# Vector-engine schedule in the chunked linear-attention stage: preparation of the backward direction's scaled queries and keys

A Trainium2 kernel in raw Bass, reviewed for correctness before it was run.

## The reference

~~~python
import jax, jax.numpy as jnp
from jax import lax
import numpy as np
D_MODEL = 1024
BATCH = 1
SEQ = 1024
DEPTH = 1
EPS = 1e-6
CONV_WIDTH = 3
D_CONV = D_MODEL
GLA_HEADS = 4
GLA_DK = D_MODEL // 2
GLA_DV = D_MODEL
GLA_HEAD_DK = GLA_DK // GLA_HEADS
GLA_HEAD_DV = GLA_DV // GLA_HEADS
GLA_LOWRANK = 16
GLA_TAU = 16.0
GLA_CHUNK = 64
PEER_HEADS = 8
PEER_NKEYS = 128
PEER_EXPERTS = PEER_NKEYS ** 2
PEER_TOPK = 16
PEER_QDIM = 256
PEER_TOK_BLOCK = 128
IN_SIZES = (D_CONV, D_CONV, D_CONV,
            GLA_DK, GLA_DK, GLA_DV, GLA_DV,
            GLA_LOWRANK, GLA_LOWRANK,
            D_MODEL, D_MODEL)
IN_SPLITS = tuple(int(s) for s in np.cumsum(IN_SIZES)[:-1])
W_IN_COLS = int(sum(IN_SIZES))
kernel_name = 'hybrid_shortconv_gla_peer_encoder_block'
def _rmsnorm(x, g):
    xf = x.astype(jnp.float32)
    xf = xf * lax.rsqrt(jnp.mean(xf * xf, axis=-1, keepdims=True) + EPS)
    return (xf * g.astype(jnp.float32)).astype(x.dtype)
def _centred_depthwise_conv(u, w, b):
    pad = CONV_WIDTH // 2
    T = u.shape[1]
    up = jnp.pad(u, ((0, 0), (pad, pad), (0, 0)))
    y = b
    for j in range(CONV_WIDTH):
        y = y + up[:, j:j + T] * w[j]
    return y
def _gla_one_direction(q, k, v, log_a):
    Bsz, T, H, dk = q.shape
    dv = v.shape[-1]
    n = T // GLA_CHUNK
    f32 = jnp.float32
    def chunks(t):
        return t.astype(f32).reshape(Bsz, n, GLA_CHUNK, H, t.shape[-1])
    q, k, v, la = chunks(q), chunks(k), chunks(v), chunks(log_a)
    b = jnp.cumsum(la, axis=2)
    b_last = b[:, :, -1]
    b_ref = b[:, :, GLA_CHUNK // 2][:, :, None]
    q_in = q * jnp.exp(b - b_ref)
    k_in = k * jnp.exp(b_ref - b)
    mask = jnp.tril(jnp.ones((GLA_CHUNK, GLA_CHUNK), dtype=bool))
    scores = jnp.einsum('bnihd,bnjhd->bnhij', q_in, k_in)
    scores = jnp.where(mask, scores, 0.0)
    o_intra = jnp.einsum('bnhij,bnjhe->bnihe', scores, v)
    k_to_end = k * jnp.exp(b_last[:, :, None] - b)
    u = jnp.einsum('bnjhd,bnjhe->bnhde', k_to_end, v)
    decay = jnp.exp(b_last)
    def step(S, inp):
        dec, uc = inp
        return dec[..., None] * S + uc, S
    S0 = jnp.zeros((Bsz, H, dk, dv), f32)
    _, S_prev = lax.scan(step, S0, (jnp.moveaxis(decay, 1, 0), jnp.moveaxis(u, 1, 0)))
    S_prev = jnp.moveaxis(S_prev, 0, 1)
    o_inter = jnp.einsum('bnihd,bnhde->bnihe', q * jnp.exp(b), S_prev)
    return (o_intra + o_inter).reshape(Bsz, T, H, dv)
def _bidirectional_gla(q, k, v, la_f, la_b):
    o_f = _gla_one_direction(q, k, v, la_f)
    def flip(t):
        return jnp.flip(t, axis=1)
    o_b = flip(_gla_one_direction(flip(q), flip(k), flip(v), flip(la_b)))
    return o_f + o_b
def _mixer(xn, w_in, conv_w, conv_b, wa_proj, decay_up_f, decay_bias_f, decay_up_b,
           decay_bias_b, gla_norm_g, wb_proj, gate_bias, w_out):
    Bsz, T, _ = xn.shape
    h = xn @ w_in
    xa, ba, ca, q, k, v, r, zf, zb, ga, gb = jnp.split(h, IN_SPLITS, axis=-1)
    ya = ba * _centred_depthwise_conv(ca * xa, conv_w, conv_b)
    out_a = ya @ wa_proj
    def heads(t, d):
        return t.reshape(Bsz, T, GLA_HEADS, d)
    qh = heads(q, GLA_HEAD_DK) * (GLA_HEAD_DK ** -0.5)
    kh = heads(k, GLA_HEAD_DK)
    vh = heads(v, GLA_HEAD_DV)
    la_f = jax.nn.log_sigmoid((zf @ decay_up_f + decay_bias_f).astype(jnp.float32)) / GLA_TAU
    la_b = jax.nn.log_sigmoid((zb @ decay_up_b + decay_bias_b).astype(jnp.float32)) / GLA_TAU
    o = _bidirectional_gla(qh, kh, vh, heads(la_f, GLA_HEAD_DK), heads(la_b, GLA_HEAD_DK))
    o = _rmsnorm(o, gla_norm_g.reshape(GLA_HEADS, GLA_HEAD_DV))
    o = o.reshape(Bsz, T, GLA_DV).astype(xn.dtype) * jax.nn.silu(r)
    out_b = o @ wb_proj
    gate_a = jax.nn.sigmoid(ga + gate_bias[0])
    gate_b = jax.nn.sigmoid(gb + gate_bias[1])
    return (gate_a * out_a + gate_b * out_b) @ w_out
def _peer(xn, wq, keys, u_tab, v_tab):
    Bsz, T, D = xn.shape
    BT = Bsz * T
    xt = xn.reshape(BT, D)
    q = (xt @ wq).reshape(BT, PEER_HEADS, 2, PEER_QDIM // 2)
    s = jnp.einsum('thpd,hpkd->thpk', q, keys).astype(jnp.float32)
    top_s, top_i = lax.top_k(s, PEER_TOPK)
    cand = (top_s[:, :, 0, :, None] + top_s[:, :, 1, None, :]).reshape(BT, PEER_HEADS, PEER_TOPK * PEER_TOPK)
    best_s, best_c = lax.top_k(cand, PEER_TOPK)
    i1 = jnp.take_along_axis(top_i[:, :, 0], best_c // PEER_TOPK, axis=-1)
    i2 = jnp.take_along_axis(top_i[:, :, 1], best_c % PEER_TOPK, axis=-1)
    experts = (i1 * PEER_NKEYS + i2).reshape(BT, PEER_HEADS * PEER_TOPK)
    gates = jax.nn.softmax(best_s, axis=-1).reshape(BT, PEER_HEADS * PEER_TOPK).astype(xn.dtype)
    nb = BT // PEER_TOK_BLOCK
    def block(args):
        xb, eb, gbk = args
        hidden = jax.nn.gelu(jnp.einsum('td,tkd->tk', xb, u_tab[eb]), approximate=False)
        return jnp.einsum('tk,tkd->td', gbk * hidden, v_tab[eb])
    out = lax.map(block, (xt.reshape(nb, PEER_TOK_BLOCK, D),
                          experts.reshape(nb, PEER_TOK_BLOCK, -1),
                          gates.reshape(nb, PEER_TOK_BLOCK, -1)))
    return out.reshape(Bsz, T, D)
def setup_inputs(seed: int = 0) -> dict:
    key = jax.random.key(seed)
    ks = jax.random.split(key, 24)
    def nrm(k, shape, scale):
        return jax.random.normal(k, shape, jnp.float32) * scale
    L = DEPTH
    return {
        'x': nrm(ks[0], (BATCH, SEQ, D_MODEL), 1.0),
        'norm1_g': 1.0 + nrm(ks[1], (L, D_MODEL), 0.02),
        'w_in': nrm(ks[2], (L, D_MODEL, W_IN_COLS), D_MODEL ** -0.5),
        'conv_w': nrm(ks[3], (L, CONV_WIDTH, D_CONV), CONV_WIDTH ** -0.5),
        'conv_b': nrm(ks[4], (L, D_CONV), 0.01),
        'wa_proj': nrm(ks[5], (L, D_CONV, D_MODEL), D_CONV ** -0.5),
        'decay_up_f': nrm(ks[6], (L, GLA_LOWRANK, GLA_DK), GLA_LOWRANK ** -0.5),
        'decay_bias_f': 1.0 + nrm(ks[7], (L, GLA_DK), 0.5),
        'decay_up_b': nrm(ks[8], (L, GLA_LOWRANK, GLA_DK), GLA_LOWRANK ** -0.5),
        'decay_bias_b': 1.0 + nrm(ks[9], (L, GLA_DK), 0.5),
        'gla_norm_g': 1.0 + nrm(ks[10], (L, GLA_DV), 0.02),
        'wb_proj': nrm(ks[11], (L, GLA_DV, D_MODEL), GLA_DV ** -0.5),
        'gate_bias': nrm(ks[12], (L, 2, D_MODEL), 0.01),
        'w_out': nrm(ks[13], (L, D_MODEL, D_MODEL), D_MODEL ** -0.5),
        'norm2_g': 1.0 + nrm(ks[14], (L, D_MODEL), 0.02),
        'peer_wq': nrm(ks[15], (L, D_MODEL, PEER_HEADS * PEER_QDIM), D_MODEL ** -0.5),
        'peer_keys': nrm(ks[16], (L, PEER_HEADS, 2, PEER_NKEYS, PEER_QDIM // 2), (PEER_QDIM // 2) ** -0.5),
        'peer_u': nrm(ks[17], (L, PEER_EXPERTS, D_MODEL), D_MODEL ** -0.5),
        'peer_v': nrm(ks[18], (L, PEER_EXPERTS, D_MODEL), (PEER_HEADS * PEER_TOPK) ** -0.5),
        'final_norm_g': 1.0 + nrm(ks[19], (D_MODEL,), 0.02),
    }
def reference(x, norm1_g, w_in, conv_w, conv_b, wa_proj, decay_up_f, decay_bias_f,
              decay_up_b, decay_bias_b, gla_norm_g, wb_proj, gate_bias, w_out, norm2_g,
              peer_wq, peer_keys, peer_u, peer_v, final_norm_g):
    for l in range(DEPTH):
        xn = _rmsnorm(x, norm1_g[l])
        x = x + _mixer(xn, w_in[l], conv_w[l], conv_b[l], wa_proj[l], decay_up_f[l],
                       decay_bias_f[l], decay_up_b[l], decay_bias_b[l], gla_norm_g[l],
                       wb_proj[l], gate_bias[l], w_out[l])
        xn = _rmsnorm(x, norm2_g[l])
        x = x + _peer(xn, peer_wq[l], peer_keys[l], peer_u[l], peer_v[l])
    return _rmsnorm(x, final_norm_g)
_drawn_inputs = setup_inputs
def setup_inputs(seed=0):
    import zlib
    import numpy as np
    out = dict(_drawn_inputs(seed))
    spreads = {}
    factors = {'conv_b': 8.0,
     'decay_up_f': 2.949,
     'decay_up_b': 2.887,
     'gla_norm_g': 8.0,
     'gate_bias': 8.0,
     'norm2_g': 8.0,
     'final_norm_g': 2.839}
    for name, (base, spread) in spreads.items():
        noise = np.random.default_rng([zlib.crc32(name.encode()), seed]).standard_normal(out[name].shape)
        drawn = base * np.exp(spread * noise) if base else spread * noise
        out[name] = __import__('jax').numpy.asarray(drawn.astype(out[name].dtype))
    for name, factor in factors.items():
        out[name] = (out[name] * factor).astype(out[name].dtype)
    return out
~~~

## The kernel before

This version passed the check below.

Parts that the change does not touch are left out, as marked.

~~~python
import numpy as np
import concourse.bass as bass
from concourse import mybir
from contextlib import ExitStack
F32 = mybir.dt.float32
F32R = mybir.dt.float32r
U32 = mybir.dt.uint32
ALU = mybir.AluOpType
ACT = mybir.ActivationFunctionType
AX = mybir.AxisListType
P = 128
T = 1024
D = 1024
NB = T // P
NC = D // P
HALF = 512
NH = 4
DK = 128
DV = 256
NE = DV // P
CH = 64
NCH = T // CH
RANK = 16
TAU = 16.0
EPS = 1e-6
PH = 8
NKEYS = 128
TOPK = 16
SLOTS = PH * TOPK
RING = 8
DB = 5
DT = DB * P
GROUP = 4
NEG = -3.4e38
S_Z, S_KQ, S_V, S_R, S_BG, S_CONV, S_AG = 0, 1, 9, 17, 25, 41, 65
class Semaphores:
    def __init__(self, nc):
        self.nc, self.taken = nc, []
    def __call__(self, name):
        self.taken.append(self.nc.alloc_semaphore(name))
# ... lines 41 to 47 left out
class Weights:
    def __init__(self, ctx, nc, sem, tag):
        self.raw = ctx.enter_context(nc.sbuf_tensor(f"w_raw_{tag}", [P, 2, NC, P], F32))
        self.hi = ctx.enter_context(nc.sbuf_tensor(f"w_hi_{tag}", [P, 2, NC, P], F32R))
        self.lo = ctx.enter_context(nc.sbuf_tensor(f"w_lo_{tag}", [P, 2, NC, P], F32R))
# ... lines 53 to 64 left out
def split_chunk(nc, pool, C, w, s, n, loaded16):
# ... lines 66 to 68 left out
    pool.wait_ge(w.high, n + 1)
    nc.gpsimd.tensor_tensor(w.lo[:, s], w.raw[:, s], w.hi[:, s].bitcast(F32), ALU.subtract).then_inc(w.split, 1)
def split_weights(nc, pool, C, w, count):
    for s in range(2):
# ... lines 73 to 77 left out
def project(nc, w, s, act_hi, act_lo, out):
    last = None
    for k in range(NC):
        for part, act, flag in ((w.hi, act_hi, 0), (w.hi, act_lo, 1), (w.lo, act_hi, 2)):
            for t in range(2):
                last = nc.tensor.matmul(out[:, t], part[:, s, k], half_of(act, t)[:, k],
                                        start=(k == 0 and flag == 0), stop=(k == NC - 1 and flag == 2))
    return last
def half_of(act, t):
    return act[t] if isinstance(act, tuple) else act[:, :, t * HALF:(t + 1) * HALF]
def norm_first(nc, A, C, xn_hi, xn_lo):
    with ExitStack() as ctx:
        sb = lambda n, s, d=F32: ctx.enter_context(nc.sbuf_tensor(n, s, d))
# ... lines 91 to 96 left out
        ps = ctx.enter_context(nc.psum_tensor("n1_ps", [P, 2, 2, HALF], F32))
# ... lines 98 to 102 left out
        with nc.Block() as block:
# ... lines 104 to 140 left out
            def _(dve):
# ... lines 142 to 146 left out
                for c in range(NC):
                    dve.wait_ge(high, c + 1)
                    nc.vector.scalar_tensor_tensor(out=xn_lo[:, c], in0=ps[:, c % 2].rearrange("p a b -> p (a b)"), scalar=C.norm1_g(c),
                                                   in1=xn_hi[:, c].bitcast(F32), op0=ALU.mult, op1=ALU.subtract).then_inc(low, 1)
            @block.tensor
            def _(pe):
# ... lines 153 to 161 left out
def gla_inputs(nc, A, C, xn_hi, xn_lo, qk, v, bcum):
    with ExitStack() as ctx:
        sb = lambda n, s, d=F32: ctx.enter_context(nc.sbuf_tensor(n, s, d))
# ... lines 165 to 169 left out
        ps = ctx.enter_context(nc.psum_tensor("gi_ps", [P, 4, 2, HALF], F32))
# ... lines 171 to 177 left out
        with nc.Block() as block:
# ... lines 179 to 182 left out
            def _(pool):
                nc.gpsimd.memset(keep[:], 1.0).then_inc(kept, 1)
                pool.wait_ge(kept, 1)
                for d, at in ((0, 0), (1, CH - 1)):
                    nc.gpsimd.memset(keep[:, d].rearrange("p (n c) -> p n c", c=CH)[:, :, at:at + 1], 0.0).then_inc(kept, 1)
                split_weights(nc, pool, C, w, n_qk - 1)
                pool.wait_ge(w.used, n_qk - 2)
# ... lines 190 to 195 left out
            def _(pe):
# ... lines 197 to 213 left out
                with pe.Fori(0, NH) as h:
                    pe.wait_ge(w.split, h * 2 + (n_qk + 2))
                    for b in range(NB):
                        if b % 2 == 0:
                            pe.wait_ge(v_out, h * 4 + b // 2)
                        for k in range(NC):
                            for i, (a, part) in enumerate(((xn_hi, w.hi), (xn_lo, w.hi), (xn_hi, w.lo))):
                                last = nc.tensor.matmul(
                                    ps[:, b // 4, (b // 2) % 2, (b % 2) * DV:(b % 2 + 1) * DV].rearrange("p (a m) -> p a m", a=2),
                                    a[:, k, b * P:(b + 1) * P], part[:, :, k], start=(b % 2 == 0 and k == 0 and i == 0),
                                    stop=(b % 2 == 1 and k == NC - 1 and i == 2), skip_group_check=True)
                        if b % 2:
                            last.then_inc(v_done, 1)
            @block.scalar
            def _(act):
# ... lines 229 to 234 left out
                def key_and_query(h):
                    for s in range(2):
                        act.wait_ge(w.used, h * 2 + (s + 2))
                        C.settle(act, "act")
                        nc.scalar.mul(qk[:, bass.ds(h * 2 + s, 1)].rearrange("p o t -> p (o t)"), ps[:, s].rearrange("p a b -> p (a b)"),
                                      1.0 if s == 0 else DK ** -0.5).then_inc(out_, 1)
                act.sem_inc(out_, 2)
                key_and_query(0)
                act.wait_ge(absed, 2 * NH)
                nc.scalar.activation(soft, soft, ACT.Exp, scale=-1.0).then_inc(exped, 1)
                key_and_query(1)
                act.wait_ge(exped, 1)
                nc.scalar.activation(soft, soft, ACT.Ln, bias=1.0).then_inc(logged, 1)
                with act.Fori(2, NH) as h:
                    key_and_query(h)
                act.wait_ge(summed, 2 * NH)
                def values(h):
                    for g in range(4):
                        act.wait_ge(v_done, h * 4 + (g + 1))
                        C.settle(act, "act")
                        nc.scalar.copy(v[:, bass.ds(h, 1), 2 * g:2 * g + 2].rearrange("p o b e -> p (o b e)"),
                                       ps[:, g // 2, g % 2]).then_inc(v_out, 1)
                with act.Fori(0, NH - 1) as h:
                    values(h)
                    for s in (1, 0):
                        act.wait_ge(w.loaded[s], h * 16 + 16 * ((n_qk + 1) // 2 + (2 if s == 0 else 1)))
                        nc.scalar.copy(w.hi[:, s], w.raw[:, s]).then_inc(v_high, 1)
                values(NH - 1)
            @block.vector
            def _(dve):
                for n in range(2 * NH):
                    d, h = n // NH, n % NH
                    dve.wait_ge(up_done, n + 1)
                    y = ps[:, 2 + n % 2].rearrange("p a b -> p (a b)")
                    nc.vector.tensor_scalar(bcum[:, d, h], y, C.decay_bias(d, h), 0.0, ALU.add, ALU.min).then_inc(up_out, 1)
                dve.wait_ge(logged, 1)
                dve.wait_ge(kept, 3)
                dve.wait_ge(up_out, 2 * NH)
                for n in range(2 * NH):
                    d, h = n // NH, n % NH
                    nc.vector.tensor_tensor(soft[:, d, h], bcum[:, d, h], soft[:, d, h], ALU.subtract).then_inc(clipped, 1)
                    dve.wait_ge(clipped, n + 1)
                    way = slice(None) if d == 0 else slice(None, None, -1)
                    nc.vector.tensor_tensor_scan(out=bcum[:, d, h, way], data0=keep[:, d, way], data1=soft[:, d, h, way],
                                                 initial=0.0, op0=ALU.mult, op1=ALU.add).then_inc(summed, 1)
                with dve.Fori(0, NH - 1) as h:
                    for n, s in enumerate((1, 0)):
                        dve.wait_ge(v_high, h * 2 + (n + 1))
                        nc.vector.tensor_tensor(w.lo[:, s], w.raw[:, s], w.hi[:, s].bitcast(F32), ALU.subtract).then_inc(w.split, 1)
def gla(nc, A, C, qk, v, bcum):
    with ExitStack() as ctx:
        sb = lambda n, s, d=F32: ctx.enter_context(nc.sbuf_tensor(n, s, d))
        sem = ctx.enter_context(Semaphores(nc))
        qki = sb("gl_qk_in", [P, 2, T])
        q_dec = sb("gl_q_dec", [P, T])
        k_end = sb("gl_k_end", [P, T])
        k_tok = sb("gl_k_tok", [P, NB, DK])
        sc = sb("gl_sc", [P, 2, NB, P])
        v_h = sb("gl_v_h", [P, NB, DV])
        state = sb("gl_state", [P, 4, DV])
        dec = sb("gl_dec", [P, 2, NCH])
        o_ps = ctx.enter_context(nc.psum_tensor("gl_o", [P, NE, 2, HALF], F32))
        sc_ps = ctx.enter_context(nc.psum_tensor("gl_sc_ps", [P, 2, 4, P], F32))
        u_ps = ctx.enter_context(nc.psum_tensor("gl_u_ps", [P, 2, HALF], F32))[:, :, 0:DV]
        (d1, d2, ex_q, ex_k, ex_end, ex_dec, ex_last, m_in, m_end, m_dec, v_in, scored, masked, turned, tok, u_done, s_done,
         inter, intra, sq, ssum, rooted, inv, o_out, zeroed) = (sem(f"gl_{n}") for n in (
             "diff", "end_diff", "exp_q", "exp_k", "exp_end", "exp_dec", "exp_last", "in_ready", "end_ready", "dec_ready", "v_copied",
             "scored", "masked", "turned", "tok_ready", "u_done", "state_ready", "inter_done", "intra_done", "squared",
             "sq_summed", "rooted", "inverted", "o_out", "zeroed"))
        def chunked(ap):
            return ap.rearrange("p (n c) -> p n c", c=CH)
        def head(tile, h):
            return tile[:, bass.ds(h, 1)].rearrange("p o t -> p (o t)")
        def sums(d, h):
            return bcum[:, d, bass.ds(h, 1)].rearrange("p o t -> p (o t)")
        def at(d, h, i):
            return chunked(sums(d, h))[:, :, i:i + 1].to_broadcast([P, NCH, CH])
        REF = (CH // 2, CH - 1 - CH // 2)
        LAST = (CH - 1, 0)
        US = NCH - 1
        with nc.Block() as block:
            @block.vector
            def _(dve):
                nc.vector.memset(sc[:], 0.0).then_inc(zeroed, 1)
                dve.wait_ge(zeroed, 1)
                with dve.Fori(0, NH) as h:
                    for d in range(2):
                        n = h * 2 + d
                        dve.wait_ge(scored, n * 2)
                        if d == 0:
                            dve.wait_ge(ssum, h)
                        nc.vector.tensor_tensor(chunked(qki[:, 1]), chunked(sums(d, h)), at(d, h, REF[d]), ALU.subtract).then_inc(d1, 1)
                        dve.wait_ge(ex_q, n + 1)
                        nc.vector.tensor_tensor(qki[:, 1], qki[:, 1], head(qk, h * 2 + 1), ALU.mult).then_inc(m_in, 1)
                        dve.wait_ge(ex_k, n + 1)
                        nc.vector.tensor_tensor(qki[:, 0], qki[:, 0], head(qk, h * 2), ALU.mult).then_inc(m_in, 1)
                        for g in range(2):
                            dve.wait_ge(scored, n * 2 + (g + 1))
                            if g == 0:
                                dve.wait_ge(intra, n)
                            C.settle(dve, "dve")
                            nc.vector.copy_predicated(sc[:, d, 4 * g:4 * g + 4], C.mask[:, d:d + 1].to_broadcast([P, 4, P]).bitcast(U32),
                                                      sc_ps[:, g]).then_inc(masked, 1)
                        dve.wait_ge(ex_last, n + 1)
                        for i in range(US):
                            c = i if d == 0 else NCH - 1 - i
                            dve.wait_ge(u_done, n * US + (i + 1))
                            if i < 4:
                                dve.wait_ge(inter, n * US)
                            else:
                                dve.wait_ge(inter, n * US + (i - 3))
                            if i == 0:
                                nc.vector.tensor_copy(state[:, 0], u_ps[:, 0]).then_inc(s_done, 1)
                            else:
                                dve.wait_ge(s_done, n * US + i)
                                nc.vector.scalar_tensor_tensor(out=state[:, i % 4], in0=state[:, (i - 1) % 4], scalar=dec[:, d, c:c + 1],
                                                               in1=u_ps[:, i % 2], op0=ALU.mult, op1=ALU.add).then_inc(s_done, 1)
                    dve.wait_ge(rooted, h + 1)
                    nc.vector.reciprocal(k_end[:], k_end[:]).then_inc(inv, 1)
                    dve.wait_ge(inv, h + 1)
                    dve.wait_ge(m_dec, h * 2 + 2)
                    dve.wait_ge(m_end, h * 2 + 2)
                    for e in range(NE):
                        nc.vector.tensor_tensor(head(qk, h * 2 + e), o_ps[:, e].rearrange("p a b -> p (a b)"), k_end[:], ALU.mult).then_inc(o_out, 1)
            @block.gpsimd
            def _(pool):
                with pool.Fori(0, NH) as h:
                    pool.wait_ge(inter, h * (2 * US))
                    C.settle(pool, "pool")
                    nc.gpsimd.tensor_copy(v_h[:], v[:, bass.ds(h, 1)].rearrange("p o b e -> p (o b) e")).then_inc(v_in, 1)
                    for d in range(2):
                        n = h * 2 + d
                        pool.wait_ge(turned, n * 2)
                        if d == 0:
                            pool.wait_ge(o_out, h * NE)
                        C.settle(pool, "pool")
                        nc.gpsimd.tensor_tensor(chunked(k_end[:]), at(d, h, LAST[d]), chunked(sums(d, h)), ALU.subtract).then_inc(d2, 1)
                        pool.wait_ge(ex_end, n + 1)
                        C.settle(pool, "pool")
                        nc.gpsimd.tensor_tensor(k_end[:], k_end[:], head(qk, h * 2), ALU.mult).then_inc(m_end, 1)
                        pool.wait_ge(ex_dec, n + 1)
                        C.settle(pool, "pool")
                        nc.gpsimd.tensor_tensor(q_dec[:], q_dec[:], head(qk, h * 2 + 1), ALU.mult).then_inc(m_dec, 1)
            @block.scalar
            def _(act):
                with act.Fori(0, NH) as h:
                    for d in range(2):
                        n = h * 2 + d
                        act.wait_ge(d1, n + 1)
                        nc.scalar.activation(qki[:, 0], qki[:, 1], ACT.Exp, scale=-1.0 / TAU).then_inc(ex_k, 1)
                        act.wait_ge(ex_k, n + 1)
                        nc.scalar.activation(qki[:, 1], qki[:, 1], ACT.Exp, scale=1.0 / TAU).then_inc(ex_q, 1)
                        act.wait_ge(d2, n + 1)
                        nc.scalar.activation(k_end[:], k_end[:], ACT.Exp, scale=1.0 / TAU).then_inc(ex_end, 1)
                        act.wait_ge(s_done, n * US)
                        C.settle(act, "act")
                        nc.scalar.activation(dec[:, d].rearrange("p (n o) -> p n o", o=1), chunked(sums(d, h))[:, :, LAST[d]:LAST[d] + 1],
                                             ACT.Exp, scale=1.0 / TAU).then_inc(ex_last, 1)
                        act.wait_ge(inter, n * US)
                        C.settle(act, "act")
                        nc.scalar.activation(q_dec[:], sums(d, h), ACT.Exp, scale=1.0 / TAU).then_inc(ex_dec, 1)
                        for g in range(2):
                            act.wait_ge(turned, n * 2 + (g + 1))
                            if g == 0:
                                act.wait_ge(u_done, n * US)
                            nc.scalar.copy(k_tok[:, 4 * g:4 * g + 4], sc_ps[:, g]).then_inc(tok, 1)
                    act.wait_ge(inter, h * (2 * US) + 2 * US)
                    for e in range(NE):
                        nc.scalar.activation(qki[:, e], o_ps[:, e].rearrange("p a b -> p (a b)"), ACT.Square).then_inc(sq, 1)
                    act.wait_ge(ssum, h + 1)
                    nc.scalar.activation(k_end[:], sc_ps[:].rearrange("p a b c -> p (a b c)"), ACT.Sqrt, bias=C.eps[:, 0:1], scale=1.0 / DV).then_inc(rooted, 1)
            @block.tensor
            def _(pe):
                with pe.Fori(0, NH) as h:
                    pe.wait_ge(v_in, h + 1)
                    for d in range(2):
                        n = h * 2 + d
                        pe.wait_ge(m_in, n * 2 + 2)
                        if d == 0:
                            pe.wait_ge(rooted, h)
                        else:
                            pe.wait_ge(tok, h * 4 + 2)
                        for b in range(NB):
                            m = nc.tensor.matmul(sc_ps[:, b // 4, b % 4], qki[:, 0, b * P:(b + 1) * P], qki[:, 1, b * P:(b + 1) * P],
                                                 start=(b % 4 == 0), stop=(b % 4 == 3), skip_group_check=True)
                            if b % 4 == 3:
                                m.then_inc(scored, 1)
                        pe.wait_ge(m_end, n + 1)
                        for g in range(2):
# ... lines 424 to 430 left out
                        for b in range(NB):
                            for e in range(NE):
                                m = nc.tensor.matmul(o_ps[:, e, b // 4, (b % 4) * P:(b % 4 + 1) * P], v_h[:, b, e * P:(e + 1) * P],
                                                     sc[:, d, b], start=(d == 0 and b % 4 == 0), stop=False, skip_group_check=True)
                        m.then_inc(intra, 1)
                        pe.wait_ge(tok, n * 2 + 2)
# ... lines 437 to 454 left out
                    for e in range(NE):
                        pe.wait_ge(sq, h * NE + (e + 1))
                        for t in range(2):
                            m = nc.tensor.matmul(sc_ps[:, t].rearrange("p a b -> p (a b)"), C.ones[:], qki[:, e, t * HALF:(t + 1) * HALF],
                                                 start=(e == 0), stop=(e == NE - 1), skip_group_check=True)
                    m.then_inc(ssum, 1)
def gla_gate(nc, A, C, xn_hi, xn_lo, o, on_hi, on_lo):
    with ExitStack() as ctx:
        sb = lambda n, s, d=F32: ctx.enter_context(nc.sbuf_tensor(n, s, d))
# ... lines 464 to 466 left out
        ps = ctx.enter_context(nc.psum_tensor("gg_ps", [P, 2, 2, HALF], F32))
        silu, mixed, high, low = (sem(f"gg_{n}") for n in ("silu", "mixed", "high", "low"))
        with nc.Block() as block:
# ... lines 470 to 494 left out
            def _(dve):
                with dve.Fori(0, NC // 2) as i:
# ... lines 497 to 500 left out
                    for s in range(2):
                        dve.wait_ge(high, i * 2 + (s + 1))
                        nc.vector.tensor_tensor(chunk(on_lo, i * 2 + s), gated[:, s], chunk(on_hi, i * 2 + s).bitcast(F32),
                                                ALU.subtract).then_inc(low, 1)
def chunk(tile, c):
    return tile[:, bass.ds(c, 1)].rearrange("p o t -> p (o t)")
def branch(nc, A, C, tag, stream, bias, act_hi, act_lo, xn_hi, xn_lo, m, add):
    with ExitStack() as ctx:
        sb = lambda n, s, d=F32: ctx.enter_context(nc.sbuf_tensor(n, s, d))
# ... lines 510 to 512 left out
        ps = ctx.enter_context(nc.psum_tensor(f"{tag}_ps", [P, 2, 2, 2, HALF], F32))
# ... lines 514 to 553 left out
def conv(nc, A, C, xn_hi, xn_lo, y_hi, y_lo):
    with ExitStack() as ctx:
        sb = lambda n, s, d=F32: ctx.enter_context(nc.sbuf_tensor(n, s, d))
# ... lines 557 to 561 left out
        ps = ctx.enter_context(nc.psum_tensor("cv_ps", [P, 3, 2, HALF], F32))
        ca_out, padded, u_done, step, y_done, high, low = (sem(f"cv_{n}") for n in ("ca_out", "padded", "u_done", "step", "y_done", "high", "low"))
        flat = lambda ap: ap.rearrange("p a b -> p (a b)")
        with nc.Block() as block:
# ... lines 566 to 589 left out
            def _(dve):
# ... lines 591 to 593 left out
                with dve.Fori(0, NC // 2) as i:
                    for s in range(2):
# ... lines 596 to 608 left out
                        dve.wait_ge(high, c + 1)
                        nc.vector.tensor_tensor(chunk(y_lo, c), y[:], chunk(y_hi, c).bitcast(F32), ALU.subtract).then_inc(low, 1)
                        dve.wait_ge(low, c + 1)
def refine_rstd(nc, dve, sem, done, rstd, root, ss, tmp, n):
# ... lines 613 to 622 left out
def out_project(nc, A, C, m, x2, ss):
    with ExitStack() as ctx:
        sb = lambda n, s, d=F32: ctx.enter_context(nc.sbuf_tensor(n, s, d))
# ... lines 626 to 631 left out
        ps = ctx.enter_context(nc.psum_tensor("op_ps", [P, 2, 2, HALF], F32))
# ... lines 633 to 636 left out
        with nc.Block() as block:
# ... lines 638 to 648 left out
            def _(pool):
                for b in range(NB):
                    pool.wait_ge(m_high, b + 1)
                    nc.gpsimd.tensor_tensor(m_lo[:, b % 2], m[:, :, b * P:(b + 1) * P], m_hi[:, b % 2].bitcast(F32), ALU.subtract).then_inc(m_split, 1)
            @block.scalar
            def _(act):
# ... lines 655 to 671 left out
            def _(pe):
                for b in range(NB):
# ... lines 674 to 676 left out
                    for k in range(NC):
                        if b == 0:
                            pe.wait_ge(w_split, k + 1)
                        for i, (a, part) in enumerate(((m_hi, w_hi), (m_hi, w_lo), (m_lo, w_hi))):
                            for t in range(2):
                                last = nc.tensor.matmul(ps[:, b % 2, t], a[:, b % 2, k], part[:, k, t * HALF:(t + 1) * HALF],
                                                        start=(k == 0 and i == 0), stop=(k == NC - 1 and i == 2))
                    last.then_inc(made, 1)
            @block.vector
            def _(dve):
                for k in range(NC):
                    dve.wait_ge(w_high, k + 1)
                    nc.vector.tensor_tensor(w_lo[:, k], raw[:, k % 2], w_hi[:, k].bitcast(F32), ALU.subtract).then_inc(w_split, 1)
                for b in range(NB):
                    dve.wait_ge(made, b + 1)
                    dve.wait_ge(x_in[b % 2], 16 * (b // 2 + 1))
                    nc.vector.tensor_tensor(x2[:, b], ps[:, b % 2].rearrange("p a b -> p (a b)"), x[:, b % 2], ALU.add).then_inc(added, 1)
def norm_second(nc, A, C, ident, x2, ss, rstd, xt_hi, xt_lo):
    with ExitStack() as ctx:
        sb = lambda n, s, d=F32: ctx.enter_context(nc.sbuf_tensor(n, s, d))
# ... lines 697 to 701 left out
        ps = ctx.enter_context(nc.psum_tensor("n2_ps", [P, 2, NC, P], F32))
        rows_in, rooted, link, scaled, turned, high, low = (sem(f"n2_{n}") for n in ("rows_in", "rooted", "link", "scaled", "turned", "high", "low"))
        made = sem("n2_made")
        with nc.Block() as block:
# ... lines 706 to 731 left out
            def _(dve):
# ... lines 733 to 741 left out
                for b in range(NB):
# ... lines 743 to 745 left out
                    nc.vector.tensor_tensor(xt_lo[b // 4][:, :, (b % 4) * P:(b % 4 + 1) * P], ps[:, b % 2],
                                            xt_hi[b // 4][:, :, (b % 4) * P:(b % 4 + 1) * P].bitcast(F32),
                                            ALU.subtract).then_inc(low, 1)
def route(nc, A, C, xt_hi, xt_lo, xe_hi, xe_lo, halves, dense_gates, experts, gates):
    with ExitStack() as ctx:
        sb = lambda n, s, d=F32: ctx.enter_context(nc.sbuf_tensor(n, s, d))
# ... lines 752 to 771 left out
        q_ps = ctx.enter_context(nc.psum_tensor("rt_q_ps", [P, 2, 2, HALF], F32))
        s_ps = ctx.enter_context(nc.psum_tensor("rt_s_ps", [P, 2, NB, NKEYS], F32))
        keys_in, q_out, made, s_out, less, exped, counted, link_, searched, picked, decode = (sem(f"rt_{n}") for n in (
            "keys_in", "q_out", "made", "s_out", "less", "exped", "counted", "link", "searched", "picked", "decode"))
        LINKS = 13
        STEPS = 14
        def slots(tile, n, h):
            return tile[..., 0:n, bass.ds(h * TOPK, TOPK)]
        with nc.Block() as block:
            @block.sync
            def _(sp):
                sp.dma_start(keys[:], A["keys"]).then_inc(keys_in, 16)
                load_weights(sp, w, A["stream_q"], 0, 2 * PH)
            @block.tensor
            def _(pe):
                pe.wait_ge(keys_in, 16)
                with pe.Fori(0, PH) as h:
                    for s in range(2):
# ... lines 790 to 800 left out
            def _(act):
                def queries(used):
                    for s in range(2):
                        act.wait_ge(w.used, used + (s + 1))
                        nc.scalar.copy(q[:, s], q_ps[:, s].rearrange("p a b -> p (a b)")).then_inc(q_out, 1)
                def head(h, more):
                    for s in range(2):
                        act.wait_ge(made, h * 2 + (s + 1))
# ... lines 809 to 818 left out
                with act.Fori(0, PH - 1) as h:
                    head(h, True)
                head(PH - 1, False)
            @block.vector
            def _(dve):
                with dve.Fori(0, PH // 2) as i:
                    for p in range(2):
# ... lines 826 to 832 left out
                        def top16(source, left, values, indices, n, end=None):
                            for at in range(2):
                                src = source if at == 0 else left
                                for c in range(n):
                                    ins = nc.vector.max(values(c, at), src(c))
                                link(ins)
                                for c in range(n):
                                    ins = nc.vector.max_index(indices(c, at), values(c, at), src(c))
                                if at == 0:
                                    for c in range(n):
                                        ins = nc.vector.match_replace(left(c), values(c, at), src(c), NEG)
                                if at == 0 or end is None:
                                    link(ins)
                                else:
# ... lines 847 to 858 left out
                        top16(flat(cand), flat(rest), lambda b, a: best[:, b, 8 * a:8 * a + 8], lambda b, a: besti[:, b, 8 * a:8 * a + 8], NB)
                        nc.vector.tensor_tensor(shifted[:], best[:], best[:, :, 0:1].to_broadcast([P, NB, TOPK]), ALU.subtract).then_inc(less, 1)
                        nc.vector.tensor_scalar(where[:, 0], besti[:], 4, None, ALU.logical_shift_right)
                        link(nc.vector.tensor_scalar(where[:, 1], besti[:], TOPK - 1, None, ALU.bitwise_and))
# ... lines 863 to 922 left out
def gate_tables(nc, A, C, ident, halves, gates, gate_chunks):
    BATCH = 8
    SLOT = 4
    QUADS = P // 4
    ROUNDS = P // BATCH // SLOT
    with ExitStack() as ctx:
        sb = lambda n, s, d=F32: ctx.enter_context(nc.sbuf_tensor(n, s, d))
# ... lines 930 to 935 left out
        t_ps = ctx.enter_context(nc.psum_tensor("gt_t_ps", [P, 4, P], F32))
        BANKS = 4
        g_ps = ctx.enter_context(nc.psum_tensor("gt_g_ps", [P, BANKS, 4, NKEYS], F32))
# ... lines 939 to 941 left out
        MADE = SLOT * BATCH // 4
        with nc.Block() as block:
# ... lines 944 to 956 left out
            def _(pe):
                for b in range(DB):
# ... lines 959 to 963 left out
                    with pe.Fori(0, ROUNDS) as i:
                        for q in range(MADE):
                            p = q * 4 // BATCH
                            if q % 2 == 0 and p < SLOT - 1:
                                pe.wait_ge(gated_pool, i * (SLOT - 1) + (b * (SLOT - 1) * ROUNDS + p + 1))
                            elif q % 2 == 0:
                                pe.wait_ge(gated_dve, i + (b * ROUNDS + 1))
                            pe.wait_ge(out_, i * MADE + (b * QUADS + q + 1))
                            for t in range(4):
                                at = q % 2 * 4 + t
                                last = nc.tensor.matmul(g_ps[:, q % BANKS, t], rows[:, p, 1, at], rows[:, p, 0, at], start=(t == 0), stop=(t == 3),
                                                        skip_group_check=True)
                            last.then_inc(made, 1)
# ... lines 977 to 1016 left out
def peer(nc, A, C, x2, rstd, xd_hi, xd_lo, experts, gates, gate_chunks):
    GROUPS = NKEYS // GROUP
    SIZES = (24, 24, 24, 24, 32)
    GU = max(SIZES)
    STEPS = len(SIZES)
    REST = GROUPS - (NB - DB) * 2 * STEPS
    assert REST >= 0 and sum(SIZES) == SLOTS and not any(n % RING for n in SIZES) and len(set(SIZES[:-1])) == 1 and STEPS % 2 == 1
    TURNS = DB * 2
    BANKS = 4
    with ExitStack() as ctx:
        sb = lambda n, s, d=F32: ctx.enter_context(nc.sbuf_tensor(n, s, d))
# ... lines 1028 to 1042 left out
        h_ps = ctx.enter_context(nc.psum_tensor("pe_h_ps", [P, 2, 2, HALF], F32))
        o_ps = ctx.enter_context(nc.psum_tensor("pe_o_ps", [P, BANKS, HALF], F32))
# ... lines 1045 to 1050 left out
        CREDIT = GU
# ... lines 1052 to 1058 left out
        with nc.Block() as block:
# ... lines 1060 to 1089 left out
            def _(pool):
                def u_low(s, c):
                    pool.wait_ge(u_high, c + 1)
                    nc.gpsimd.tensor_tensor(u_lo[:, s], u_raw[:, s], u_hi[:, s].bitcast(F32), ALU.subtract).then_inc(u_split, 1)
                u_low(0, 0)
                u_low(1, 1)
# ... lines 1096 to 1114 left out
            def _(act):
# ... lines 1116 to 1122 left out
                def dense(g, between=None):
                    for j in range(GROUP):
# ... lines 1125 to 1133 left out
                        nc.scalar.copy(a_hi[:, j], g_in[:, j % 2]).then_inc(a_high, 1)
                        if j == GROUP // 2 and between:
                            between()
                def indices(b, side, k, size, place):
# ... lines 1138 to 1157 left out
            def _(pe):
                def hidden_of(g, j):
# ... lines 1160 to 1162 left out
                    for k in range(NC):
                        for i, (u, x) in enumerate(((u_hi, xd_hi), (u_hi, xd_lo), (u_lo, xd_hi))):
                            for n in range(2):
                                last = nc.tensor.matmul(h_ps[:, j % 2, n, 0:DT // 2], u[:, j % 2, k], x[:, k, n * DT // 2:(n + 1) * DT // 2], start=(k == 0 and i == 0),
                                                        stop=(k == NC - 1 and i == 2))
                    last.then_inc(h_done, 1)
                def out_of(g):
                    pe.wait_ge(v_split, g * GROUP + GROUP)
                    pe.wait_ge(a_split, g * GROUP + GROUP)
                    for n in range(TURNS):
# ... lines 1173 to 1175 left out
                        for j in range(GROUP):
                            for i, (x, v) in enumerate(((a_hi, v_hi), (a_hi, v_lo), (a_lo, v_hi))):
                                last = nc.tensor.matmul(o_ps[:, n % BANKS], x[:, j, tb * P:(tb + 1) * P], v[:, j, half * HALF:(half + 1) * HALF],
                                                        start=(j == 0 and i == 0), stop=(j == GROUP - 1 and i == 2))
                        last.then_inc(o_done, 1)
                hidden_of(0, 0)
# ... lines 1182 to 1190 left out
            def _(dve):
# ... lines 1192 to 1194 left out
                def dense_v(g, j):
                    dve.wait_ge(v_high, g * GROUP + (j + 1))
                    nc.vector.tensor_tensor(v_lo[:, j], v_raw[:, j % 2], v_hi[:, j].bitcast(F32), ALU.subtract).then_inc(v_split, 1)
                def dense_gate(g, j):
                    c = g * GROUP + j
# ... lines 1200 to 1202 left out
                def dense_low(g, j):
                    dve.wait_ge(a_high, g * GROUP + (j + 1))
                    nc.vector.tensor_tensor(a_lo[:, j], g_in[:, j % 2], a_hi[:, j].bitcast(F32), ALU.subtract).then_inc(a_split, 1)
                def dense_add(g, n):
                    place = x2[:, n // 2, (n % 2) * HALF:(n % 2 + 1) * HALF]
                    dve.wait_ge(o_done, g * TURNS + (n + 1))
                    nc.vector.tensor_tensor(place, o_ps[:, n % BANKS], place, ALU.add).then_inc(added, 1)
                def group(g, size, gathered):
                    dense = [step for j in range(GROUP) for step in ((dense_gate, dense_v, j), (dense_low, None, j))]
                    dense += [(dense_add, None, n) for n in range(TURNS)]
                    for at, (first, second, j) in enumerate(dense):
                        for n in range(at * size // len(dense), (at + 1) * size // len(dense)):
                            gathered(n)
                        first(g, j)
                        if second:
                            second(g, j)
                with dve.Fori(0, NB - DB) as b:
# ... lines 1220 to 1238 left out
                    C.settle(dve, "dve")
                    def sums(k, size, place, b=b):
                        rows = b * (2 * SLOTS // RING * 16) + (SLOTS // RING * 16) + k * (SIZES[0] // RING * 16)
                        def add(n):
# ... lines 1243 to 1248 left out
                        group(b * (2 * STEPS) + STEPS + k, size, add)
                    steps_of(dve.Fori, sums)
                    dve.wait_ge(used, (b + 1) * (2 * SLOTS) + CREDIT)
                    nc.vector.tensor_tensor(row, row, acc[:], ALU.add).then_inc(summed, 1)
                with dve.Fori(GROUPS - REST, GROUPS) as g:
                    group(g, 0, None)
def final_norm(nc, A, C, x2, out):
    with ExitStack() as ctx:
        sb = lambda n, s, d=F32: ctx.enter_context(nc.sbuf_tensor(n, s, d))
# ... lines 1258 to 1286 left out
def build(nc, A, gate_chunks, out):
    with ExitStack() as ctx:
        C = Consts(ctx, nc)
        def sb(c, n, shape, d=F32, side=None):
            return c.enter_context(nc.sbuf_tensor(n, shape, d, side=side) if side else nc.sbuf_tensor(n, shape, d))
# ... lines 1292 to 1327 left out
def kernel(**inputs):
    import concourse.bacc as bacc
    from concourse.bass_utils import run_bass_kernel_spmd
    I = {k: np.asarray(a) for k, a in inputs.items()}
# ... lines 1332 to 1362 left out
    A = {n: nc.dram_tensor(f"in_{n}", a.shape, mybir.dt.from_np(a.dtype), kind="ExternalInput").ap() for n, a in arrays.items()}
    out = nc.dram_tensor("out_x", (T, D), F32, kind="ExternalOutput").ap()
    gate_chunks = nc.dram_tensor("gate_chunks", (NKEYS, P, DT), F32, kind="Internal").ap()
# ... lines 1366 to 1368 left out
class Consts:
    NCOL = 72
    def __init__(self, ctx, nc):
        self.eps = ctx.enter_context(nc.sbuf_tensor("c_eps", [P, 1], F32))
        self.begun = ctx.enter_context(nc.semaphore("c_begun"))
        self.passed = {e: ctx.enter_context(nc.semaphore(f"c_passed_{e}")) for e in ("act", "dve", "pool")}
    def place_mixers(self, ctx, nc):
        sb = lambda n, s, d=F32: ctx.enter_context(nc.sbuf_tensor(n, s, d))
# ... lines 1377 to 1390 left out
~~~

## The change

Within each head, the Vector engine used to prepare the backward direction's decayed queries and keys only after finishing all fifteen state updates of the forward direction, so ScalarE and TensorE waited at the turn. The change puts the three preparation steps into helpers and, for the backward direction, issues them inside the forward recurrence at steps 4, 9 and 11. The gaps leave ScalarE time to compute both exponentials, and the score matmuls of the second direction can start as soon as TensorE leaves the first. Arithmetic, buffers and semaphore totals stay the same.

~~~diff
--- before.py
+++ after.py
@@ -316,19 +316,27 @@
             @block.vector
             def _(dve):
                 nc.vector.memset(sc[:], 0.0).then_inc(zeroed, 1)
                 dve.wait_ge(zeroed, 1)
+                def difference(h, d):
+                    dve.wait_ge(scored, (h * 2 + d) * 2)
+                    if d == 0:
+                        dve.wait_ge(ssum, h)
+                    nc.vector.tensor_tensor(chunked(qki[:, 1]), chunked(sums(d, h)), at(d, h, REF[d]), ALU.subtract).then_inc(d1, 1)
+                def queries_in(h, d):
+                    dve.wait_ge(ex_q, h * 2 + (d + 1))
+                    nc.vector.tensor_tensor(qki[:, 1], qki[:, 1], head(qk, h * 2 + 1), ALU.mult).then_inc(m_in, 1)
+                def keys_in(h, d):
+                    dve.wait_ge(ex_k, h * 2 + (d + 1))
+                    nc.vector.tensor_tensor(qki[:, 0], qki[:, 0], head(qk, h * 2), ALU.mult).then_inc(m_in, 1)
+                ahead = {4: difference, 9: queries_in, 11: keys_in}
                 with dve.Fori(0, NH) as h:
                     for d in range(2):
                         n = h * 2 + d
-                        dve.wait_ge(scored, n * 2)
                         if d == 0:
-                            dve.wait_ge(ssum, h)
-                        nc.vector.tensor_tensor(chunked(qki[:, 1]), chunked(sums(d, h)), at(d, h, REF[d]), ALU.subtract).then_inc(d1, 1)
-                        dve.wait_ge(ex_q, n + 1)
-                        nc.vector.tensor_tensor(qki[:, 1], qki[:, 1], head(qk, h * 2 + 1), ALU.mult).then_inc(m_in, 1)
-                        dve.wait_ge(ex_k, n + 1)
-                        nc.vector.tensor_tensor(qki[:, 0], qki[:, 0], head(qk, h * 2), ALU.mult).then_inc(m_in, 1)
+                            difference(h, 0)
+                            queries_in(h, 0)
+                            keys_in(h, 0)
                         for g in range(2):
                             dve.wait_ge(scored, n * 2 + (g + 1))
                             if g == 0:
                                 dve.wait_ge(intra, n)
@@ -336,8 +344,10 @@
                             nc.vector.copy_predicated(sc[:, d, 4 * g:4 * g + 4], C.mask[:, d:d + 1].to_broadcast([P, 4, P]).bitcast(U32),
                                                       sc_ps[:, g]).then_inc(masked, 1)
                         dve.wait_ge(ex_last, n + 1)
                         for i in range(US):
+                            if d == 0 and i in ahead:
+                                ahead[i](h, 1)
                             c = i if d == 0 else NCH - 1 - i
                             dve.wait_ge(u_done, n * US + (i + 1))
                             if i < 4:
                                 dve.wait_ge(inter, n * US)
~~~

## The check

The check is the build for the chip, then a run in the instruction-level simulator with its race detector on. The run must end, and the outputs must be finite and agree with the reference within bounds. The ways it can end:

A. it passes
B. a data race: two accesses to the same memory (SBUF, PSUM or DRAM) that nothing orders, a PSUM bank conflict among them
C. a semaphore race: a wait that different increments can meet, or an increment or clear that is not ordered with a wait and can change what the wait sees
D. deadlock or hang: instructions wait on each other for ever, whether the build finds the cycle, the simulator stops, or the run times out
E. NaN or inf turns up in an output or on the way
F. wrong values: finite, but they differ from the reference by more than the check allows
G. a read of memory that was never written or still holds another tile's data, or an access out of bounds
H. the build refuses the kernel: no space, an operand or instruction that the hardware rules do not allow, or a check of the builder such as low-precision accumulation
I. the chip stops the program with an error

## The review, before the run

Notation: `n = 2h + d`, `US = 15`. Only Vector order inside `gla` changes, so the questions are whether the early writes land on live data, whether a new wait cycle appears, and whether a later stage relied on the old delay.

**`qki`, the buffer reused early.** `difference(h, 1)` overwrites `qki[:, 1]` at i = 4 of d = 0. Its last readers are the d = 0 score matmuls. The helper keeps `dve.wait_ge(scored, (h * 2 + d) * 2)`, which is 4h+2, exactly both groups of d = 0. ScalarE's d = 0 exponentials were already awaited through `ex_q` and `ex_k` at 2h+1. ScalarE then overwrites `qki[:, 0]` only after `d1` reaches 2h+2, which comes after that `scored` wait. The `Square` writes into `qki` wait for `inter` at 30h+30, after TensorE has used the d = 1 scores. The next head's `difference(h+1, 0)` still waits for `ssum`. Safe.

**Deadlock, the most plausible risk.** At i = 9 Vector waits for `ex_q` ≥ 2h+2.
- ScalarE must first finish d = 0: `ex_end`, `dec`, `q_dec` and the two `k_tok` copies. The `k_tok` copies precede the u matmuls, whose `u_done` Vector has already seen. The others precede them on the same queue.
- ScalarE next waits for `d1` at 2h+2, raised at i = 4, and runs `ex_k` and `ex_q`.
- Its wait `s_done, n * US` for d = 1 (30h+15, all forward states) comes after `ex_q`, so it cannot hold Vector's i = 9 or i = 11. Had it come first, this would be a cycle.
- GpSimd's d = 1 work needs `turned` 4h+2 and then `ex_end`. Vector waits for neither inside the recurrence.

**Counts.** `d1` rises 2 per head and `m_in` 4 per head, as before. TensorE's `m_in` thresholds are 4h+2 and 4h+4. The d = 1 block no longer calls the helpers, so nothing is issued twice. 4, 9 and 11 all lie within `range(US)`. Each of these semaphores has one incrementing engine. The third `m_in` increment of a head follows `scored` 4h+2, hence follows TensorE's wait at 4h+2, so no wait can be met by the wrong increment.

**Stages that may start sooner.** `m_in` 4h+4 no longer implies that all forward state updates are complete.
- `sc_ps`: d = 1 scores still need `pe.wait_ge(tok, h * 4 + 2)`, so ScalarE has read both transposed banks. The masked copies preceded the transposes.
- `u_ps` and `state`: TensorE reaches d = 1 only after its fifteen `inter` steps, the last of which needs state 14. The lines are omitted, but `inter` consumes every state. This deserves the least trust, since a u write there could have leaned on the old `m_in` order; in-order TensorE with an `s_done` wait closes it.
- `k_end`: ScalarE's d = 1 exponential can now run during the forward recurrence. GpSimd's rewrite already waits for `turned`, and the forward pass then uses `k_tok`.
- `q_dec` and `dec[:, 1]`: still gated by `inter` and `s_done` at 30h+15.
- `k_tok`: d = 1 copies need d = 1 `turned` and `u_done`.

**`qk` and `bcum`.** `bcum` is only read. Vector's reads of `qk` are covered by `m_in` 4h+4, which TensorE awaits before it raises `scored` 4h+4, which Vector awaits before the `o_out` writes; for GpSimd's reads these writes still follow `m_dec` and `m_end` at 2h+2.

**Vector's own order.** Between `difference` and `queries_in` there are only state updates on `state` and `u_ps`. The read of `qki[:, 1]` follows `ex_q`, which follows `d1`, so there is no unsynchronised read-after-write on one engine.

**Build.** Shapes, access patterns, dtypes and instruction kinds are unchanged. The loop-variable expressions equal the old ones. The helpers take `h` and `d` as arguments, so there is no stale closure. No allocation is added.

**Numerics and initialisation.** Same operations on the same values; every read has a prior write.

Chances: A 93%, B 2.5%, C 1%, D 1.5%, E 0.3%, F 0.7%, G 0.3%, H 0.5%, I 0.2%.
Forecast: A.

## The result

The version passed the check.

## Which parts matter

Each of these was run through the same check:

- the change without its part at lines 323 to 330 (from `dve.wait_ge(scored, n * 2)`) of the kernel before: failed with a data race ("RaceCondition: Single-core race (core 0) / READ(gl_qk_in) without proper synchronization with prior op WRITE(gl_qk_in) which is DVE instruction #72, but this READ is only synchronized with DVE instructions through #70. / Prior Instruction I-1170 : DVE TensorTensor wait:S[gl_scored]>=R[DVE_tmp_1081] out=[dt.float32@gl_qk_in_set+1024:[[2048, 128], [1, 1024]]] in=[dt.float32@bcum_set:R[DVE_tmp_1089][[8192, 128], [1, 1024]], dt.float32@bcum_set:R[DVE_tmp_1095][[8192, 128], [64, 16], [0, 64]]] op=AluOpType.subtract  update:S[gl_diff]++1")
- the change without its part at lines 340 to 340 (from `c = i if d == 0 else NCH - 1 - i`) of the kernel before: deadlocked ("DeadlockException: Deadlock detected! / simulate(): machine quiescent with 8 timeline(s) still parked — deadlock: /   core 0 I-1153: parked on SemWait { wait: SyncWait { sync_type: semaphore, id: 115, ant_name: Some("gl_scored"), wait_mode: sem_ge_reg, wait_value: None, wait_reg: Some("DVE_tmp_1149") }, receive_overhead_ns: 11 }")

## Why

The change moves three Vector instructions per head earlier and removes the same three from the d = 1 block. Write n = 2h + d and US = 15. It holds because each moved step is issued exactly once and each keeps the wait that guards its buffer.

**Issued once, not twice.** One run kept the old lines 323 to 330 while the calls at steps 4, 9 and 11 stayed. The backward preparation was then issued twice per head, so `d1` would rise by three and `m_in` by six against unchanged thresholds. That version failed with a race on `gl_qk_in`. The report names a Vector subtract into `gl_qk_in_set+1024` that waits on `gl_scored`, and a read ordered only through Vector instruction #70 when the write is #72. A repeated difference fits: its `scored` wait at 4h+2 is already met, and so is the `ex_q` wait at 2h+2 of the repeated multiply behind it, so Vector may read `qki[:, 1]` before its own subtract has landed. The numbers agree: Vector's newest wait on its own work, `s_done` at i = 14, covers the update at i = 13, and the update at i = 14 stands between that one and the subtract. The message names neither the reader nor the trip, so this pairing is an inference.

**Issued at all.** The other run left out the calls inside the state loop. In Vector's order, the d = 1 masked copy waits with `dve.wait_ge(scored, n * 2 + (g + 1))`. In TensorE's order, `pe.wait_ge(m_in, n * 2 + 2)` stands before the d = 1 score matmuls that raise `scored`. In the first trip `m_in` reaches 2 and TensorE needs 4. Vector needs `scored` 3 and only 2 arrive. The next `m_in` increments lie in the following trip, behind Vector's own wait. The tool reports a wait on `gl_scored` with a Vector register, which agrees.

**Reuse of `qki` at step 4.** The last readers of the forward contents are the d = 0 score matmuls. Vector has already waited for `scored` 4h+2 at the second masked copy, and `difference(h, 1)` waits for the same value. ScalarE overwrites `qki[:, 0]` only after `act.wait_ge(d1, n + 1)` at 2h+2, which follows that subtract. Moving the subtract ahead of the masked copies with a wait of 4h would let it write under running matmuls (not run).

**No cycle at steps 9 and 11.** Vector waits there for `ex_q` and `ex_k` at 2h+2. ScalarE runs both right after its wait for `d1` at 2h+2. Its `act.wait_ge(s_done, n * US)`, which for d = 1 needs all forward states, stands later in its queue. If that wait stood before the two exponentials, Vector at step 9 and ScalarE would wait on each other (not run).

**No early increment meets a wait.** The third `m_in` increment of a head follows `scored` 4h+2. TensorE must already have passed its wait for `m_in` 4h+2 to produce that value.

**What the earlier start leaves guarded.** The d = 1 scores reuse `sc_ps` after `pe.wait_ge(tok, h * 4 + 2)`. `dec` and `q_dec` keep their waits on `s_done` and `inter` at 30h+15.

No run varies the positions 4, 9 and 11, and none gives a timing. TensorE's waits in the transpose and recurrence lines are not printed, so the pass stands in for them.

## On a chip

The pass does not show that the new order is faster. The SBUF page of the Trainium skill says a Vector instruction with two SBUF inputs and a GpSimd instruction that reads SBUF contend, and the later one is blocked until the first ends, so the moved multiplies may stall against GpSimd's work on `k_end`. No chip run is shown.

## The review in hindsight

The forecast was right. Two steps decided it. One was the deadlock trace, which placed ScalarE's `s_done, n * US` wait after `ex_q` and added "Had it come first, this would be a cycle". The other was the count that the d = 1 block "no longer calls the helpers, so nothing is issued twice". The two runs with a part left out break exactly that count, one by issuing the preparation twice and the other by never issuing it.

A small point concerns `qki`. The review rests the reuse on the wait kept inside `difference`. At step 4 Vector has already passed `scored` 4h+2 in the masked-copy loop, so for this call the helper's wait adds no ordering. The conclusion is unaffected.

## What to carry to other kernels

When a step is hoisted out of one loop section into another, count its issues per trip in both places: here a leftover copy gave a data race and a missing copy gave a deadlock. For the new position, check that the last readers of the reused buffer are already awaited. Check also that the engine now waited on needs, before the awaited increment, nothing the waiting engine issues later.
